# A change to a kernel

A Trainium2 kernel in raw Bass for eight cores. Each change is traced through the code before it is run; then its result is given, and at the end why.

## The inputs

From the reference program:

~~~python
D_MODEL = 1024
BATCH = 8
SEQ = 2048
DEPTH = 2
GRID_W = 64
CTX_LEN = 256
NORM_EPS = 1e-6
ROPE_BASE = 10000.0
RW_HEADS = 6
RW_HEAD_DIM = 64
RW_WIDTH = RW_HEADS * RW_HEAD_DIM
RW_DECAY_LORA = 64
RW_ICLR_LORA = 64
RW_GATE_LORA = 128
RW_GN_EPS = 64e-5
RW_IN = 3 * RW_WIDTH + 2 * RW_DECAY_LORA + 2 * RW_ICLR_LORA + RW_GATE_LORA
RW_SPLITS = (RW_WIDTH, 2 * RW_WIDTH, 3 * RW_WIDTH, 3 * RW_WIDTH + 2 * RW_DECAY_LORA,
             3 * RW_WIDTH + 2 * RW_DECAY_LORA + 2 * RW_ICLR_LORA)
HY_WIDTH = 256
HY_ORDER = 2
HY_SHORT_K = 3
HY_EMB_DIM = 33
HY_FILTER_HIDDEN = 64
HY_DECAY_TARGET = 1e-2
HY_FAST_DECAY = 0.3
HY_SLOW_DECAY = 1.5
HY_IN = (HY_ORDER + 1) * HY_WIDTH
NA_HEADS = 6
NA_HEAD_DIM = 64
NA_WIDTH = NA_HEADS * NA_HEAD_DIM
NA_WIN_ROWS = 8
NA_WIN_COLS = 16
NA_IN = 3 * NA_WIDTH
N_BRANCH = 3
GATE_IN = N_BRANCH * D_MODEL
P_IN = RW_IN + HY_IN + NA_IN + GATE_IN
IN_SPLITS = (RW_IN, RW_IN + HY_IN, RW_IN + HY_IN + NA_IN)
FF_DENSE = 2816
N_EXPERTS = 8
~~~

The reference program's inputs, by name, type and shape, before any split over the cores:

~~~text
x: float32 [8, 2048, 1024]
c: float32 [8, 1024]
ctx: float32 [8, 256, 1024]
c_ctx: float32 [1024]
ada_w: float32 [2, 1024, 6144]
ada_b: float32 [2, 6144]
norm1_g: float32 [2, 1024]
norm2_g: float32 [2, 1024]
w_in: float32 [2, 1024, 6528]
rw_shift: float32 [2, 2, 1536]
rw_w0: float32 [2, 2, 384]
rw_w2: float32 [2, 2, 64, 384]
rw_a0: float32 [2, 2, 384]
rw_a2: float32 [2, 2, 64, 384]
rw_g2: float32 [2, 128, 384]
rw_kk: float32 [2, 384]
rw_ka: float32 [2, 384]
rw_rk: float32 [2, 6, 64]
rw_gn_g: float32 [2, 384]
rw_gn_b: float32 [2, 384]
hy_conv_w: float32 [2, 3, 768]
hy_conv_b: float32 [2, 768]
hy_f_w1: float32 [2, 33, 64]
hy_f_b1: float32 [2, 64]
hy_f_w2: float32 [2, 64, 64]
hy_f_b2: float32 [2, 64]
hy_f_w3: float32 [2, 64, 1024]
hy_f_freq: float32 [2, 64]
hy_skip: float32 [2, 2, 256]
na_q_gain: float32 [2, 64]
na_k_gain: float32 [2, 64]
na_rpb: float32 [2, 6, 15, 31]
w_br_rw: float32 [2, 384, 1024]
w_br_hy: float32 [2, 256, 1024]
w_br_na: float32 [2, 384, 1024]
w_out: float32 [2, 1024, 1024]
ff_w1: float32 [1, 1024, 2816]
ff_w3: float32 [1, 1024, 2816]
ff_w2: float32 [1, 2816, 1024]
moe_router: float32 [1, 1024, 8]
moe_w1: float32 [1, 8, 1024, 3584]
moe_w3: float32 [1, 8, 1024, 3584]
moe_w2: float32 [1, 8, 3584, 1024]
~~~

## The kernel

This version passes the check below. Parts that the changes do not touch are left out, as marked.

~~~python
import math
from contextlib import ExitStack
import numpy as np
import ml_dtypes
import concourse.bass as bass
import concourse.mybir as mybir
from concourse.bass_utils import run_bass_kernel_spmd
F32 = mybir.dt.float32
BF16 = mybir.dt.bfloat16
I32 = mybir.dt.int32
ALU = mybir.AluOpType
AF = mybir.ActivationFunctionType
AX = mybir.AxisListType
D = 1024
SEQ = 2048
LC = 256
T = LC + SEQ
NT = T // 128
DEPTH = 2
GRID_W = 64
RW_W = 384
RW_IN = 1536
HY_W = 256
HY_IN = 768
NA_W = 384
NA_IN = 1152
P_IN = 6528
TOKC = P_IN - RW_IN
FF_DENSE = 2816
FF_EXPERT = 3584
NE = 8
NFB = FF_EXPERT // 512
# ... lines 33 to 40 stand in the diff
UROWS = T + 4
def urow(t):
    return 1 + t if t < LC else 3 + t
class Dep:
    __slots__ = ("w", "r")
    def __init__(self):
        self.w = None
        self.r = {}
class Locks:
    def __init__(self, items):
        self.free = list(items)
    def take(self):
        while not self.free:
            yield
        return self.free.pop(0)
    def give(self, x):
        self.free.append(x)
class Emitter:
    EPOCH = 24000
    def __init__(self, nc):
        self.nc = nc
        self.engs = {"pe": nc.tensor, "act": nc.scalar, "dve": nc.vector, "pool": nc.gpsimd, "sp": nc.sync}
        self.sems = {}
        self.epoch = {}
        self.cnt = {}
        for e in ("pe", "act", "dve", "pool"):
            self.epoch[e] = 0
            self.cnt[e] = 0
            self.sems[(e, 0)] = nc.alloc_semaphore(f"s_{e}_0")
# ... lines 70 to 103 left out
    def op(self, e, fn, reads=(), writes=()):
# ... lines 105 to 121 left out
    def group(self, fns, reads=(), writes=()):
# ... lines 123 to 142 left out
    def dma(self, q, out, in_, reads=(), writes=(), **kw):
        self._wait(q, self._collect(q, reads, writes))
        slot = self.dslot[q]
        self.dslot[q] += 1
        n = len(self.dsems[q])
        key = self.dsems[q][slot % n]
        use = slot // n
        if use > 0:
            self._wait(q, [(key, 16 * use)])
        ins = self.engs[q].dma_start(out=out, in_=in_, **kw)
        ins.then_inc(self.sems[key], 16)
        ev = (key, 16 * (use + 1))
        self.dlast[key] = ev[1]
        for d in reads:
            d.r[key] = ev[1]
        for d in writes:
            d.w = ev
            d.r = {}
        self.n_ins += 1
        return ins
    def idma(self, out, oi, in_, ii, reads=(), writes=()):
# ... lines 164 to 172 left out
        off = lambda a: None if a is None else bass.IndirectOffsetOnAxis(ap=a, axis=0)
        ins = self.engs[q].indirect_dma_start(out, off(oi), in_, off(ii))
# ... lines 175 to 209 left out
def host_constants():
# ... lines 211 to 255 left out
    for blk in range(4):
        for i in range(16):
            Pm[blk * 32 + i, blk * 32 + 16 + i] = -1.0
            Pm[blk * 32 + 16 + i, blk * 32 + i] = 1.0
# ... lines 260 to 285 left out
    c["mo_wi"] = np.ascontiguousarray(np.tile((np.arange(128)[:, None, None] + 128 * np.arange(NFB)[None, None, :]).astype(np.float32), (1, NSLOT, 1)))
    c["mo_j"] = np.ascontiguousarray(np.tile(np.arange(NSLOT, dtype=np.float32)[None, :], (128, 1)))
# ... lines 288 to 298 left out
def row_bc(ap_row, nparts=128):
    return bass.AP(ap_row.tensor, ap_row.offset, [[0, nparts]] + [list(x) for x in ap_row.ap[1:]])
class Builder:
    def __init__(self, layers=(0, 1), taps=(), inject=()):
        self.nc = nc = bass.Bass("TRN2", target_bir_lowering=False)
        self.em = Emitter(nc)
# ... lines 305 to 310 left out
        self.psall = nc.alloc_psum_tensor("psall", [128, 4096], F32)
# ... lines 312 to 315 left out
    def inp(self, name, shape, dtype=F32):
        a = self.nc.dram_tensor(name, list(shape), dtype, kind="ExternalInput").ap()
        self.I[name] = a
        return a
    def out(self, name, shape, dtype=F32):
        a = self.nc.dram_tensor(name, list(shape), dtype, kind="ExternalOutput").ap()
        self.outs[name] = a
        return a
    def scratch(self, name, shape, dtype=F32):
        return self.nc.dram_tensor(name, list(shape), dtype).ap()
    def sb(self, st, name, shape, dtype=F32):
        self.uid += 1
        return st.enter_context(self.nc.sbuf_tensor(f"{name}_{self.uid}", list(shape), dtype))
# ... lines 329 to 332 left out
    def load_const(self, st, name, dtype=F32, q="sp"):
        a = self.I[name]
        t = self.sb(st, name, list(a.shape), dtype)
# ... lines 336 to 338 left out
    def load_bc(self, st, name, row_ap, n, nparts=128):
# ... lines 340 to 343 left out
    def declare(self):
# ... lines 345 to 362 left out
        self.inp("moe_router", [1, D, NE])
        self.inp("moe_w1", [1, NE, D, FF_EXPERT]); self.inp("moe_w3", [1, NE, D, FF_EXPERT])
        self.inp("moe_w2", [1, NE, FF_EXPERT, D])
        hc = host_constants()
        for k, v in hc.items():
            self.inp(k, list(v.shape), BF16 if v.dtype == ml_dtypes.bfloat16 else F32)
# ... lines 369 to 372 left out
        self.xres = self.scratch("xres", [T, D])
# ... lines 374 to 378 left out
        self.w13c = self.scratch("w13c", [NE, NFB, 128, 2, 8, 512], BF16)
        self.w2c = self.scratch("w2c", [NE, NFB, 128, 4, D], BF16)
        self.hsort = self.scratch("hsort", [NROW, D], BF16)
        self.ysort = self.scratch("ysort", [NROW, D])
# ... lines 383 to 389 left out
    def tap(self, name, src_ap, shape, reads=()):
        if name in self.taps:
            o = self.out("tap_" + name, shape)
            self.em.dma("sp", o, src_ap, reads=list(reads))
    def res_rows(self, t):
        if self.xres_valid:
            return self.xres[t * 128:(t + 1) * 128, :]
# ... lines 397 to 401 left out
        st = self.gst
# ... lines 403 to 407 left out
        em = self.em
# ... lines 409 to 437 left out
        em = self.em
# ... lines 439 to 448 left out
        for S_, dS, _, _ in AB.values():
            self.em.op("dve", lambda e, S_=S_: e.scalar_tensor_tensor(S_[:], S_[:], 1.0, G, ALU.add, ALU.mult), reads=[dS, self.d_modv] + dG, writes=[dS])
    def rms_steps(self, X, dX, hm, dhm, hb, dhb, s0, s1, ds, A_, dA):
        em = self.em
# ... lines 453 to 458 left out
        em = self.em
# ... lines 460 to 466 left out
        em.group([lambda e, k=k: e.transpose(pb[:, k * 128:(k + 1) * 128], hb[:, k * 128:(k + 1) * 128], self.ident_b[:]) for k in range(8)],
                 reads=[dhb, self.d_ident_b], writes=[dp])
# ... lines 469 to 472 left out
    def stepper(self, makers, depth):
        state = {"active": [], "i": 0, "done": 0}
        def advance(n):
            while state["done"] < min(n, len(makers)):
                if len(state["active"]) < depth and state["i"] < len(makers):
                    state["active"].append(makers[state["i"]]()); state["i"] += 1
                for g in list(state["active"]):
# ... lines 480 to 488 left out
    def head(self, li):
        em = self.em
        with ExitStack() as st:
            P = self.dense_bufs(st)
            blks, load = self.proj_blocks(li, P)
            NX, N = 8, 4
            xt = [self.sb(st, f"xt{i}", [128, D]) for i in range(NX)]; dxt = [Dep() for _ in range(NX)]
            g = self.sb(st, "gn", [128, D]); dg = Dep()
            def ldx(t):
                em.dma("sp", xt[t % NX][:], self.res_rows(t), writes=[dxt[t % NX]])
            for t in range(NX):
                ldx(t)
# ... lines 501 to 510 left out
            def gen(t):
                b, x = t % N, t % NX
                yield from self.norm_steps(t, xt[x][:], dxt[x], hm[b][:], dhm[b], hb[b][:], dhb[b], ss[:, 2 * t:2 * t + 1], ss[:, 2 * t + 1:2 * t + 2], dss[t], AB[1 if t < 2 else 0], P["hT"], P["dhT"][t], psf)
                if t + NX < NT:
                    ldx(t + NX)
# ... lines 516 to 527 left out
    def proj_in(self, li, P, og, dog, ensure, blks, load):
        em = self.em
# ... lines 530 to 533 left out
        for bi, (c0, cn, kind) in enumerate(blks):
# ... lines 535 to 558 left out
            else:
                for t in range(NT):
# ... lines 561 to 566 left out
                    elif oi % 2:
# ... lines 568 to 574 left out
    def merge(self, li, last, st, post, singles, pairs, pre=None):
        em = self.em
        tiles = list(range(2, NT)) if last else list(range(NT))
# ... lines 578 to 596 left out
        psf, prf, inb = Locks(singles), Locks(pairs), Locks([0, 1, 2])
        def tile_gen(i, t):
# ... lines 599 to 602 left out
            m, dm, xt, dxt, mb, dmb = m_[b4], dm_[b4], xt_[b4], dxt_[b4], mb_[b4], dmb_[b4]
# ... lines 604 to 610 left out
            em.dma("act", xt[:], self.res_rows(t), reads=[self.dx[t]], writes=[dxt])
# ... lines 612 to 620 left out
            for br, (k0, k1) in enumerate(((0, 3), (3, 5), (5, 8))):
                pk = yield from prf.take()
                pr, dpr = self.psall[:, pk * 512:pk * 512 + 1024], [self.psd[pk], self.psd[pk + 1]]
                em.group([lambda e, k=k, nb=nb, pr=pr, k0=k0, k1=k1: e.matmul(pr[:, nb * 512:(nb + 1) * 512], ycT[:, k, :], wbr[:, k, nb * 512:(nb + 1) * 512], start=(k == k0), stop=(k == k1 - 1)) for nb in range(2) for k in range(k0, k1)],
                         reads=[dycT, dwbr[br]], writes=dpr)
                em.op("dve", lambda e, pr=pr, br=br: e.tensor_tensor(g[:, br, :], pr, g[:, br, :], ALU.mult), reads=dpr + [dg[br]], writes=[dg[br]])
                prf.give(pk)
# ... lines 628 to 642 left out
            pk = yield from prf.take()
            pr, dpr = self.psall[:, pk * 512:pk * 512 + 1024], [self.psd[pk], self.psd[pk + 1]]
            em.group([lambda e, k=k, nb=nb: e.matmul(pr[:, nb * 512:(nb + 1) * 512], mT[:, k, :], wo[:, k, nb * 512:(nb + 1) * 512], start=(k == 0), stop=(k == 7)) for nb in range(2) for k in range(8)],
                     reads=[dmT, dwo], writes=dpr)
            em.op("dve", lambda e: e.tensor_tensor(m[:], pr, Gt[:], ALU.mult), reads=dpr + [dG, self.d_modv], writes=[dm])
            prf.give(pk)
            em.op("dve", lambda e: e.tensor_tensor(xt[:], m[:], xt[:], ALU.add), reads=[dm, dxt], writes=[dxt])
            yield
            yield from post(i, t, xt[:], dxt, m[:], dm, mb[:], dmb, psf)
            em.dma("sp", self.xres[r0:r0 + 128, :], xt[:], reads=[dxt], writes=[self.dx[t]])
# ... lines 653 to 655 left out
    def mid(self, li):
        em = self.em
        FF, FB = FF_DENSE, 256
        nblk = FF // FB
        with ExitStack() as st:
# ... lines 661 to 668 left out
                em.dma("pool", W[b][:, 0, :, :], w1v[:, :, fb * FB:(fb + 1) * FB], writes=[P["dwx"][b]])
                em.dma("pool", W[b][:, 1, :, :], w3v[:, :, fb * FB:(fb + 1) * FB], writes=[P["dwx"][b]])
            with ExitStack() as s1:
                AB = self.load_ab(s1, li, 2, True)
                ss = self.sb(s1, "ss", [128, 2 * NT]); dss = [Dep() for _ in range(NT)]
                self.scale_ab(AB, li, 2, hT[:, 0, 0:2 * D].bitcast(F32), dhT)
                def post(i, t, X, dX, m, dm, mb, dmb, psf):
                    yield from self.norm_steps(t, X, dX, m, dm, mb, dmb, ss[:, 2 * t:2 * t + 1], ss[:, 2 * t + 1:2 * t + 2], dss[t], AB[1 if t < 2 else 0], hT, dhT[t], psf)
                def pre():
                    load13(0); load13(1)
                self.merge(li, False, s1, post, [0, 1], [2, 4, 6], pre)
            with ExitStack() as s2:
                og = [self.sb(s2, f"og{i}", [128, 512]) for i in range(8)]; dog = [Dep() for _ in range(8)]
                acc = self.sb(s2, "acc", [128, NT, D]); dacc = [Dep() for _ in range(NT)]
                w2b = [self.sb(s2, f"w2b{i}", [128, 2, D], BF16) for i in range(2)]; dw2 = [Dep(), Dep()]
                gT = self.sb(s2, "gT", [128, 2, T], BF16)
                tokblocks = [(s, min(512, T - s)) for s in range(0, T, 512)]
                dgT = [Dep() for _ in tokblocks]
                xt = [self.sb(s2, f"fxt{i}", [128, D]) for i in range(3)]; dxt = [Dep() for _ in range(3)]
                hb = [self.sb(s2, f"fhb{i}", [128, D], BF16) for i in range(3)]; dhb = [Dep() for _ in range(3)]
                ss = self.sb(s2, "fss", [128, 2 * NT]); dss = [Dep() for _ in range(NT)]
                G2 = {w: self.load_bc(s2, "G2", self.mod_row(li, w, 5), D) for w in (0, 1)}
                AB = self.load_ab(s2, li + 1, 1, True)
                self.scale_ab(AB, li + 1, 1, xt[2][:], [dxt[2]])
                P["wi"] = nblk
                blks, pload = self.proj_blocks(li + 1, P)
                def load2(fb):
                    em.dma("pool", w2b[fb % 2][:], w2v[:, fb * 2:(fb + 1) * 2, :], writes=[dw2[fb % 2]])
                si = 0
                load2(0)
                zb = self.sb(s2, "zerob", [128, 1, D], BF16); dzb = Dep()
                em.op("dve", lambda e: e.memset(zb[:], 0.0), writes=[dzb])
                for j in range(NROW // MS):
                    em.dma("act", self.hsort[j * MS:(j + 1) * MS, :].rearrange("(a p) f -> p a f", p=128), zb[:].to_broadcast([128, 4, D]), reads=[dzb], writes=[Dep()])
                def up(fb, ib):
                    nonlocal si
                    b = fb % 2
                    for s, n in tokblocks[ib:ib + 1]:
                        rd = [P["dwx"][b]] + dhT[s // 128:(s + n) // 128]
                        for fc in range(2):
                            p1, dp1 = self.psum(); p3, dp3 = self.psum()
                            for a, (pp, dpp) in enumerate(((p1, dp1), (p3, dp3))):
                                em.group([lambda e, k=k, pp=pp, a=a: e.matmul(pp[:, 0:n], W[b][:, a, k, fc * 128:(fc + 1) * 128], hT[:, k, s:s + n], start=(k == 0), stop=(k == 7)) for k in range(8)], reads=rd, writes=[dpp])
                            sb_ = og[si % 4]; dsb = dog[si % 4]; si += 1
                            em.op("act", lambda e: e.activation(sb_[:, 0:n], p1[:, 0:n], AF.Silu), reads=[dp1], writes=[dsb])
                            em.op("dve", lambda e: e.tensor_tensor(gT[:, fc, s:s + n], p3[:, 0:n], sb_[:, 0:n], ALU.mult), reads=[dp3, dsb], writes=[dgT[ib]])
                def down(fb, t):
                    b = fb % 2
                    for nb in range(2):
                        ps, dp = self.psum()
                        em.group([lambda e, fc=fc: e.matmul(ps[:], gT[:, fc, t * 128:(t + 1) * 128], w2b[b][:, fc, nb * 512:(nb + 1) * 512], start=(fc == 0), stop=(fc == 1)) for fc in range(2)], reads=[dgT[t // 4], dw2[b]], writes=[dp])
                        asl = acc[:, t, nb * 512:(nb + 1) * 512]
                        if fb == 0:
                            em.op("dve", lambda e: e.tensor_copy(asl, ps[:]), reads=[dp], writes=[dacc[t]])
                        else:
                            em.op("dve", lambda e: e.tensor_tensor(asl, ps[:], asl, ALU.add), reads=[dp, dacc[t]], writes=[dacc[t]])
                for fb in range(nblk):
                    if 1 <= fb < nblk - 1:
                        load13(fb + 1)
                    if fb == nblk - 1:
                        pload(0)
                    if fb + 1 < nblk:
                        load2(fb + 1)
                    if fb < nblk - 1:
                        for ib in range(len(tokblocks)):
# ... lines 734 to 736 left out
                def tail(t):
                    x, dx_ = xt[t % 3], dxt[t % 3]
                    a = acc[:, t, :]; da = dacc[t]
                    w = 1 if t < 2 else 0
                    em.dma("sp", x[:], self.xres[t * 128:(t + 1) * 128, :], reads=[self.dx[t]], writes=[dx_])
# ... lines 742 to 749 left out
                    em.dma("sp", self.xres[t * 128:(t + 1) * 128, :], x[:], reads=[dx_], writes=[self.dx[t]])
# ... lines 751 to 754 left out
    def run_gens(self, makers, depth):
        active = []
        i = 0
        while i < len(makers) or active:
            if len(active) < depth and i < len(makers):
                active.append(makers[i]()); i += 1
            for g in list(active):
# ... lines 762 to 765 left out
    def precast_plan(self, li):
        plan = []
        W1, W3, W2 = self.I["moe_w1"][li // 2], self.I["moe_w3"][li // 2], self.I["moe_w2"][li // 2]
        for e_ in range(NE):
# ... lines 770 to 778 left out
        for _ in range(n):
# ... lines 780 to 784 left out
    def moe(self, li):
        em = self.em
        I = self.I
        NTL = SEQ // 128
        MAGIC_BIG = 1e30
        with ExitStack() as st:
            pos_i = self.sb(st, "pos_i", [128, NTL, 2], I32); dpos = Dep()
            wts = self.sb(st, "wts", [128, NTL, 2]); dwts = Dep()
            widx = self.sb(st, "widx", [128, NSLOT, NFB], I32); dwidx = Dep()
            G2, dG2 = self.load_bc(st, "G2", self.mod_row(li, 0, 5), D)
            with ExitStack() as st2:
                hbs = self.sb(st2, "hbs", [128, NTL, D], BF16); dhbs = [Dep() for _ in range(NTL)]
                G, dG = self.load_bc(st2, "G", I["norm2_g"][li:li + 1, :], D)
                S_, dS = self.load_bc(st2, "S", self.mod_row(li, 0, 4), D)
                B_, dB = self.load_bc(st2, "Bm", self.mod_row(li, 0, 3), D)
                em.op("dve", lambda e: e.scalar_tensor_tensor(S_[:], S_[:], 1.0, G[:], ALU.add, ALU.mult), reads=[dS, dG, self.d_modv], writes=[dS])
                Rt = self.sb(st2, "Rt", [128, 8, NE]); dRt = Dep()
                em.dma("sp", Rt[:], I["moe_router"][li // 2].rearrange("(k p) e -> p k e", p=128), writes=[dRt])
                lts, dlts = self.load_const(st2, "mo_ltri", BF16)
                onesb, dones = self.load_const(st2, "mo_ones", BF16)
                jv, djv = self.load_const(st2, "mo_j")
                hmT = [self.sb(st2, f"hmT{i}", [128, 8, 128]) for i in range(2)]; dhmT = [Dep(), Dep()]
                ss = self.sb(st2, "ss", [128, 2 * NTL]); dss = [Dep() for _ in range(NTL)]
                lps, dlps = self.ps[7], self.psd[7]
                def post(i, tt, X, dX, m, dm, mb, dmb, psf):
# ... lines 810 to 824 left out
                    em.group([lambda e, k=k: e.matmul(lps[:, t * NE:(t + 1) * NE], hmT[b][:, k, :], Rt[:, k, :], start=(k == 0), stop=(k == 7)) for k in range(8)],
# ... lines 826 to 831 left out
                shp = [128, NTL, NE]
                lg = self.sb(st2, "lg", shp); eq = [self.sb(st2, f"eq{i}", shp) for i in range(2)]; l2 = self.sb(st2, "l2", shp); ex = self.sb(st2, "ex", shp)
                selb = self.sb(st2, "selb", shp, BF16); rank = self.sb(st2, "rank", shp); sec = self.sb(st2, "sec", shp)
                rio = self.sb(st2, "rio", [128, 1, NE])
                m = [self.sb(st2, f"mx{i}", [128, NTL, 1]) for i in range(2)]
                w_ = [self.sb(st2, f"w_{i}", [128, NTL, 1]) for i in range(2)]
                posf = self.sb(st2, "posf", [128, NTL, 2]); ne = self.sb(st2, "ne", [128, 1, NE]); th = self.sb(st2, "th", [128, 9, NE]); ab = self.sb(st2, "ab", [128, 2, NE]); ends = self.sb(st2, "ends", [128, 2, NE])
                off = self.sb(st2, "off", [128, 4, NE]); ejf = self.sb(st2, "ejf", [128, NSLOT]); ejb = self.sb(st2, "ejb", [128, 2, NSLOT]); tj = self.sb(st2, "tj", [128, NSLOT, NE])
                dd = Dep()
                V = lambda fn, r=(): em.op("dve", fn, reads=[dd] + list(r), writes=[dd])
                bc = lambda a: a[:].to_broadcast(shp)
                V(lambda e: e.tensor_copy(lg[:].rearrange("p t e -> p (t e)"), lps[:, 0:NTL * NE]), [dlps])
                src = lg
                for i in range(2):
                    V(lambda e, i=i, src=src: e.reduce_max(m[i][:, :, 0], src[:], AX.X))
                    V(lambda e, i=i, src=src: e.tensor_tensor(eq[i][:], src[:], bc(m[i]), ALU.is_equal))
                    if i == 0:
                        V(lambda e: e.tensor_scalar(rio[:, 0, :], jv[:, 0:NE], -1.0, 16.0, ALU.mult, ALU.add), [djv])
                    V(lambda e, i=i: e.tensor_tensor(ex[:], eq[i][:], rio[:].to_broadcast(shp), ALU.mult))
                    V(lambda e: e.reduce_max(w_[0][:, :, 0], ex[:], AX.X))
                    V(lambda e, i=i: e.tensor_tensor(eq[i][:], ex[:], bc(w_[0]), ALU.is_equal))
                    if i == 0:
                        V(lambda e: e.scalar_tensor_tensor(l2[:], eq[0][:], -MAGIC_BIG, lg[:], ALU.mult, ALU.add))
                        src = l2
                V(lambda e: e.tensor_tensor(w_[1][:], m[1][:], m[0][:], ALU.subtract))
                em.op("act", lambda e: e.activation(w_[1][:], w_[1][:], AF.Exp), reads=[dd], writes=[dd])
                V(lambda e: e.tensor_tensor(selb[:], eq[0][:], eq[1][:], ALU.add))
                ps, dp = self.psum()
                sv = selb[:].rearrange("p t e -> p (t e)")
                W_ = NTL * NE
                fns = [lambda e: e.matmul(ps[:, 0:W_], lts[:], sv, start=True, stop=False)]
                for k in range(1, NTL):
                    fns.append(lambda e, k=k: e.matmul(ps[:, k * NE:W_], onesb[:], sv[:, 0:W_ - k * NE], start=False, stop=(k == NTL - 1)))
                for k in range(NTL):
                    fns.append(lambda e, k=k: e.matmul(ps[:, W_:W_ + NE], onesb[:], sv[:, k * NE:(k + 1) * NE], start=(k == 0), stop=(k == NTL - 1)))
                em.group(fns, reads=[dd, dlts, dones], writes=[dp])
                V(lambda e: e.tensor_copy(ne[:, 0, :], ps[:, W_:W_ + NE]), [dp])
                V(lambda e: e.tensor_copy(rank[:].rearrange("p t e -> p (t e)"), ps[:, 0:W_]), [dp])
                for k in range(8):
                    V(lambda e, k=k: e.tensor_scalar(th[:, k, :], ne[:, 0, :], MH * k + 0.5, None, ALU.is_gt))
                the = th[:].rearrange("p k e -> p e k")
                V(lambda e: e.reduce_sum(ab[:, 1, :], the[:, :, 0:8], AX.X))
                V(lambda e: e.reduce_sum(ab[:, 0, :], the[:, :, 1:8:2], AX.X))
                V(lambda e: e.scalar_tensor_tensor(ab[:, 1, :], ab[:, 0, :], -2.0, ab[:, 1, :], ALU.mult, ALU.add))
                V(lambda e: e.tensor_copy(ends[:, :, 0:1], ab[:, :, 0:1]))
# ... lines 877 to 883 stand in the diff
                V(lambda e: e.tensor_tensor(off[:, 3, :], off[:, 3, :], off[:, 1, :], ALU.mult))
                V(lambda e: e.tensor_tensor(off[:, 2, :], off[:, 2, :], off[:, 3, :], ALU.add))
                V(lambda e: e.tensor_scalar(off[:, 0, :], off[:, 0, :], float(MS), None, ALU.mult))
                V(lambda e: e.tensor_scalar(off[:, 3, :], ab[:, 0, :], float(MS), None, ALU.mult))
                V(lambda e: e.tensor_tensor(off[:, 2, :], off[:, 2, :], off[:, 0, :], ALU.subtract))
                V(lambda e: e.tensor_tensor(off[:, 2, :], off[:, 2, :], off[:, 3, :], ALU.subtract))
                V(lambda e: e.tensor_tensor(sec[:], rank[:], off[:, 3:4, :].to_broadcast(shp), ALU.is_ge))
                V(lambda e: e.tensor_tensor(sec[:], sec[:], off[:, 2:3, :].to_broadcast(shp), ALU.mult))
                V(lambda e: e.tensor_tensor(rank[:], rank[:], off[:, 0:1, :].to_broadcast(shp), ALU.add))
                V(lambda e: e.tensor_tensor(rank[:], rank[:], sec[:], ALU.add))
                for i in range(2):
                    V(lambda e, i=i: e.tensor_tensor(ex[:], eq[i][:], rank[:], ALU.mult))
                    V(lambda e, i=i: e.reduce_sum(posf[:, :, i], ex[:], AX.X))
                em.op("dve", lambda e: e.tensor_copy(pos_i[:], posf[:]), reads=[dd], writes=[dpos])
                for t in range(NTL):
                    for i in range(2):
                        em.idma(self.hsort, pos_i[:, t, i:i + 1], hbs[:, t, :], None, reads=[dpos, dhbs[t], self.d_hzero], writes=[Dep()])
                j3 = jv[:].rearrange("p (j o) -> p j o", o=1).to_broadcast([128, NSLOT, NE])
                for q in range(2):
                    V(lambda e, q=q: e.tensor_tensor(tj[:], j3, ends[:, q:q + 1, :].to_broadcast([128, NSLOT, NE]), ALU.is_ge), [djv])
                    V(lambda e, q=q: e.reduce_sum(ejb[:, q, :], tj[:], AX.X))
                eb = ejb[:, 1, :]
                rev = bass.AP(eb.tensor, eb.offset + NSLOT - 1, [list(eb.ap[0]), [-1, NSA]])
                V(lambda e: e.tensor_tensor(ejf[:, 0:NSA], rev, ejb[:, 0, 0:NSA], ALU.subtract))
# ... lines 908 to 914 stand in the diff
                em.op("dve", lambda e: e.tensor_copy(widx[:], wif[:]), reads=[dwif], writes=[dwidx])
                V(lambda e: e.tensor_scalar(w_[0][:], w_[1][:], 1.0, None, ALU.add))
                V(lambda e: e.reciprocal(w_[0][:], w_[0][:]))
                em.op("dve", lambda e: e.tensor_copy(wts[:, :, 0:1], w_[0][:]), reads=[dd], writes=[dwts])
                em.op("dve", lambda e: e.tensor_tensor(wts[:, :, 1:2], w_[0][:], w_[1][:], ALU.mult), reads=[dd], writes=[dwts])
# ... lines 920 to 925 stand in the diff
            NW = 3
            w13b = [self.sb(s4, f"w13b{i}", [128, 2, 8, 512], BF16) for i in range(NW)]
            w2b = [self.sb(s4, f"w2b{i}", [128, 4, D], BF16) for i in range(NW)]
            dw13 = [Dep() for _ in range(NW)]; dw2 = [Dep() for _ in range(NW)]
            gT = [self.sb(s4, f"mgT{i}", [128, 4, MS], BF16) for i in range(2)]; dgT = [Dep(), Dep()]
            sil = [self.sb(s4, f"sil{i}", [128, MS]) for i in range(2)]; dsil = [Dep(), Dep()]
            acc = [self.sb(s4, f"macc{i}", [128, 4, D]) for i in range(2)]; dacc = [[Dep() for _ in range(8)] for _ in range(2)]
            dys = Dep(); ys = []
            w13v = self.w13c.rearrange("e f p a k n -> (e f p) (a k n)")
            w2v = self.w2c.rearrange("e f p c n -> (e f p) (c n)")
            order = []
            ia = ib = 0
            for q in range(NSLOT):
                if ib < NSB and (q + 1) * NSB >= (ib + 1) * (NSLOT - 1) and q:
                    order.append((NSA + ib, NSA * MS + ib * MH, MH)); ib += 1
                else:
                    order.append((ia, ia * MS, MS)); ia += 1
            assert ia == NSA and ib == NSB
            def load_w(blk):
                j, fb = divmod(blk, NFB)
                b = blk % NW
                ix = widx[:, order[j][0], fb:fb + 1]
                em.idma(w13b[b][:].rearrange("p a k n -> p (a k n)"), None, w13v, ix, reads=[dwidx], writes=[dw13[b]])
                em.idma(w2b[b][:].rearrange("p c n -> p (c n)"), None, w2v, ix, reads=[dwidx], writes=[dw2[b]])
            def load_rows(j):
                _, r0, n = order[j]
                em.dma("act", rows[j % 2][:, 0:n // 128, :], self.hsort[r0:r0 + n, :].rearrange("(a p) f -> p a f", p=128), reads=[], writes=[drow[j % 2]])
            def prep(j):
                b = j % 2
# ... lines 955 to 964 left out
            NBLK = NSLOT * NFB
            load_rows(0)
            for i in range(NW - 1):
# ... lines 968 to 971 left out
            def up(blk):
                nonlocal si
                j, fb = divmod(blk, NFB)
                b = blk % NW
                n = order[j][2]
                for fc in range(4):
# ... lines 978 to 983 left out
                    em.op("dve", lambda e, sb_=sb_, p3=p3, fc=fc: e.tensor_tensor(gT[blk % 2][:, fc, 0:n], p3[:, 0:n], sb_[:, 0:n], ALU.mult), reads=[dp3, dsb], writes=[dgT[blk % 2]])
            def down(blk):
                j, fb = divmod(blk, NFB)
                b = blk % NW
                A = acc[j % 2]
                _, r0, n = order[j]
                for a in range(n // 128):
                    for nb in range(2):
                        ps, dp = self.psum()
                        em.group([lambda e, fc=fc, ps=ps, a=a, nb=nb: e.matmul(ps[:], gT[blk % 2][:, fc, a * 128:(a + 1) * 128], w2b[b][:, fc, nb * 512:(nb + 1) * 512], start=(fc == 0), stop=(fc == 3)) for fc in range(4)],
                                 reads=[dgT[blk % 2], dw2[b]], writes=[dp])
                        asl = A[:, a, nb * 512:(nb + 1) * 512]
                        da = dacc[j % 2][a * 2 + nb]
                        if fb == 0:
                            em.op("act", lambda e, ps=ps, asl=asl: e.activation(asl, ps[:], AF.Copy), reads=[dp], writes=[da])
                        else:
                            em.op("dve", lambda e, ps=ps, asl=asl: e.tensor_tensor(asl, ps[:], asl, ALU.add), reads=[dp, da], writes=[da])
                    if fb == NFB - 1:
                        das = dacc[j % 2][a * 2:a * 2 + 2]
                        em.op("dve", lambda e, a=a: e.tensor_tensor(A[:, a, :], A[:, a, :], G2[:], ALU.mult), reads=das + [dG2], writes=das)
                        d_ = Dep(); ys.append(d_)
                        em.dma("act", self.ysort[r0 + a * 128:r0 + (a + 1) * 128, :], A[:, a, :], reads=das, writes=[d_])
            for blk in range(NBLK):
                j, fb = divmod(blk, NFB)
                up(blk)
                if fb == 3 and j + 1 < NSLOT:
                    prep(j + 1)
                    if j + 2 < NSLOT:
                        load_rows(j + 2)
                if blk > 0:
# ... lines 1014 to 1038 stand in the diff
        C_Q = HY_IN
        NEG = -30000.0
        with ExitStack() as st:
            qT = self.sb(st, "qT", [128, 3, T], BF16); kT = self.sb(st, "kT", [128, 3, T], BF16)
            dq = [Dep() for _ in range(NT)]; dk = [Dep() for _ in range(NT)]
            V = self.sb(st, "V", [128, NT, NA_W], BF16); dV = [Dep() for _ in range(NT)]
            gI = self.sb(st, "naI", [128, 6, 832]); gE = self.sb(st, "naE", [128, 6, 14, 64]); dgI = Dep(); dgE = Dep()
            mk = self.sb(st, "namk", [128, 64]); dmk = Dep()
            zz = self.sb(st, "nazz", [128, 256]); dzz = Dep()
            G = self.I["na_G"][li]
            iv = gI[:, :, 0:576].rearrange("p h (a c) -> p h a c", a=9)
            dctx = Dep(); dhalf = Dep()
            em.op("dve", lambda e: e.memset(gI[:, :, 576:832], 0.0), writes=[dctx])
            em.op("dve", lambda e: e.memset(zz[:], 0.0), writes=[dzz])
            em.op("dve", lambda e: e.memset(iv[0:64, :, 8, :], NEG), writes=[dhalf])
            em.op("dve", lambda e: e.memset(iv[64:128, :, 0, :], NEG), writes=[dhalf])
            for j in range(2):
                pj = slice(64 * j, 64 * j + 64)
                em.dma("act", mk[pj, :], self.I["na_mask"], writes=[dmk])
                em.dma("act", gE[pj, :, :, :], G[:, :, 1 - j:15 - j, :], writes=[dgE])
                em.dma("act", iv[pj, :, j:j + 8, :], G[:, :, 3:11, :], writes=[dgI])
            mkb = lambda n: mk[:].rearrange("p (a c) -> p a c", a=1).to_broadcast([128, n, 64])
            def bias_steps():
                for h in range(6):
                    em.op("pool", lambda e, h=h: e.tensor_tensor(iv[:, h, :, :], iv[:, h, :, :], mkb(9), ALU.add), reads=[dgI, dmk, dhalf], writes=[dgI])
                    em.op("pool", lambda e, h=h: e.tensor_tensor(gE[:, h, :, :], gE[:, h, :, :], mkb(14), ALU.add), reads=[dgE, dmk], writes=[dgE])
                    yield
            gain = self.sb(st, "nagain", [128, 2, 64]); dgain = Dep()
            for j in range(2):
# ... lines 1068 to 1112 left out
            def prep_b(t):
# ... lines 1114 to 1117 left out
                em.op("dve", lambda e: e.tensor_tensor(j12(qkr[q][:]), j12(qkr[q][:]), ssm[:, t, :].rearrange("p (j o) -> p j o", o=1).to_broadcast([128, 12, 64]), ALU.mult), reads=[dqkr[q], dssm[t]], writes=[dqkr[q]])
                yield
                for qk in range(2):
                    em.op("pool", lambda e, qk=qk: e.tensor_tensor(j12(qkb[b][:])[:, qk * 6:qk * 6 + 6, :], j12(qkr[q][:])[:, qk * 6:qk * 6 + 6, :], gain[:, qk:qk + 1, :].to_broadcast([128, 6, 64]), ALU.mult),
# ... lines 1122 to 1145 left out
            def unit(u, g, h, qt, r0, a0, row0):
                need = [0, 1] if r0 is None else [0, 1, qt] + list(range(2 + r0 // 2, 2 + r0 // 2 + (5 if a0 is None else 4)))
# ... lines 1148 to 1181 left out
                elif a0 is None:
# ... lines 1183 to 1210 left out
                if h == 5:
# ... lines 1212 to 1214 left out
                    em.op("dve", lambda e: e.tensor_tensor(orow[gg][:], O[:, 0:384].rearrange("p (h v) -> p h v", h=6), sm[gg][:].to_broadcast([128, 6, 64]), ALU.mult), reads=[dO, dsm[gg]], writes=[dorow[gg]])
# ... lines 1216 to 1243 left out
    def hyena_seq(self, li, n, tag, tok0):
        em = self.em
# ... lines 1246 to 1250 left out
        with ExitStack() as st:
# ... lines 1252 to 1260 left out
            with ExitStack() as st2:
                w1 = self.sb(st2, "hyw1", [33, 64]); w2 = self.sb(st2, "hyw2", [64, 64]); w3 = self.sb(st2, "hyw3", [64, 1024]); dw = Dep()
                zT = self.sb(st2, "hyzT", [33, n]); dz = Dep()
                em.dma("sp", zT[:], I["hyz_" + tag], writes=[dz])
                em.dma("sp", w1[:], I["hy_f_w1"][li], writes=[dw]); em.dma("sp", w2[:], I["hy_f_w2"][li], writes=[dw]); em.dma("sp", w3[:], I["hy_f_w3"][li], writes=[dw])
                cols = self.sb(st2, "hycols", [64, 8]); dc = Dep()
                for j, nm in enumerate(("hy_f_freq", "hy_f_b1", "hy_f_b2")):
                    em.dma("sp", cols[:, j:j + 1], I[nm][li:li + 1, :].rearrange("o n -> n o"), writes=[dc], allow_slow_non_contiguous=True)
                dec = self.sb(st2, "hydec", [128, npc, 256]); ddec = Dep()
                em.dma("sp", dec[:], I["hydec_" + tag], writes=[ddec])
                ones, dones = self.load_const(st2, "ones_f")
# ... lines 1272 to 1274 left out
                h1T = self.sb(st2, "h1T", [64, n]); h2T = self.sb(st2, "h2T", [64, n])
                dh1 = [Dep() for _ in range(nb_)]; dh2 = [Dep() for _ in range(nb_)]
                NA_ = 3
                arg = [self.sb(st2, f"hyarg{i}", [64, 512]) for i in range(NA_)]; t1 = [self.sb(st2, f"hyt1{i}", [64, 512]) for i in range(NA_)]
                darg = [Dep() for _ in range(NA_)]; dt1 = [Dep() for _ in range(NA_)]
                ai = [0]
                def mlp(i):
                    s = i * 512
                    m = min(512, n - s)
                    for (wm, kk_, src, dsrc, dst, ddst, bcol) in ((w1, 33, zT, dz, h1T, dh1[i], 3), (w2, 64, h1T, dh1[i], h2T, dh2[i], 4)):
# ... lines 1285 to 1290 left out
                        em.op("dve", lambda e: e.tensor_scalar(T_[:, 0:m], A_[:, 0:m], PI, -2 * PI, ALU.is_gt, ALU.mult), reads=[dA], writes=[dT_])
# ... lines 1292 to 1299 left out
                he = self.sb(st2, "hye", [128, npc, 512], BF16); ho = self.sb(st2, "hyo", [128, npc, 512], BF16); dhe = [Dep() for _ in range(npc)]
                NF = 3
                hF = [self.sb(st2, f"hF{i}", [128, 1024]) for i in range(NF)]; dhF = [Dep() for _ in range(NF)]
                ab = [self.sb(st2, f"hyabs{i}", [128, 1024]) for i in range(NF)]; dab = [Dep() for _ in range(NF)]
                self.ps_n = 6
                pl = [(self.ps[6], self.psd[6]), (self.ps[7], self.psd[7])]
                def filt(pc):
                    b = pc % NF
                    pss = [self.psum(), self.psum()]
                    for blk in range(2):
                        ps, dp = pss[blk]
                        em.op("pe", lambda e, ps=ps, blk=blk: e.matmul(ps[:], h2T[:, pc * 128:(pc + 1) * 128], w3[:, blk * 512:(blk + 1) * 512], start=True, stop=True), reads=[dh2[pc * 128 // 512], dw], writes=[dp])
                    yield
                    for blk in range(2):
                        ps, dp = pss[blk]
                        em.op("dve", lambda e, ps=ps, blk=blk: e.tensor_tensor(hF[b][:, blk * 512:(blk + 1) * 512].rearrange("p (a c) -> p a c", a=2), ps[:].rearrange("p (a c) -> p a c", a=2),
                                                                             dec[:, pc:pc + 1, :].to_broadcast([128, 2, 256]), ALU.mult), reads=[dp, ddec], writes=[dhF[b]])
# ... lines 1317 to 1324 left out
                    em.op("dve", lambda e: e.tensor_tensor(o3(ho[:, pc, :]), hv[:, :, 0, :], hv[:, :, 1, :], ALU.subtract), reads=[dhF[b]], writes=[dhe[pc]])
                    yield
                    for blk in range(2):
                        em.op("pe", lambda e, blk=blk: e.matmul(pl[blk][0][:], ones[:], ab[b][:, blk * 512:(blk + 1) * 512], start=(pc == 0), stop=(pc == npc - 1)), reads=[dab[b], dones], writes=[pl[blk][1]])
                    yield
                tb = [[self.sb(st2, f"tb{i}{j}", [128, npc, 128], BF16) for j in range(2)] for i in range(2)]
# ... lines 1331 to 1342 left out
                ta = [self.sb(st2, f"hyta{i}", [128, 2, 512]) for i in range(2)]; dta = [Dep(), Dep()]
                self.ps_n = 8
                for fc in range(nc_):
# ... lines 1346 to 1352 left out
                    for j in range(2):
# ... lines 1354 to 1356 left out
                        for img, op in ((0, ALU.add), (1, ALU.subtract)):
# ... lines 1358 to 1362 left out
            zb = self.sb(st, "hyzb", [128, npc, HY_W], BF16); dzb = [Dep() for _ in range(npc)]
            xg = [self.sb(st, f"hyxg{i}", [128, npc, HY_W]) for i in range(2)]; dxg = [Dep(), Dep()]
            yT = self.sb(st, "hyyT", [128, 2, n], BF16); dyT = Dep()
            with ExitStack() as st3:
                raw = [self.sb(st3, f"hyraw{i}", [128, n]) for i in range(2)]; draw = [Dep(), Dep()]
                cT = [self.sb(st3, f"hycT{i}", [128, 2, nq]) for i in range(2)]; dcT = [Dep(), Dep()]
                def strm(ct):
# ... lines 1370 to 1375 left out
                    ev = lambda a, k: R[:, a:a + 2 * k - 1:2] if False else bass.AP(R[:].tensor, R[:].offset + a, [list(R[:].ap[0]), [2, k]])
                    od = lambda a, k: bass.AP(R[:].tensor, R[:].offset + a, [list(R[:].ap[0]), [-2, k]])
# ... lines 1378 to 1385 left out
                    for t0 in range(0, npc, 4):
# ... lines 1387 to 1396 left out
                        if s == 0:
                            em.op("pool", lambda e, t0=t0, k=k: e.tensor_copy(zb[:, t0:t0 + k, hf * 128:(hf + 1) * 128], z[:, t0:t0 + k, hf * 128:(hf + 1) * 128]), reads=dd, writes=dzb[t0:t0 + k])
# ... lines 1399 to 1412 left out
            def fwd(o, fc):
# ... lines 1414 to 1416 left out
                for (tab, ps, dp) in ((Ct, pP, dP), (St, pQ, dQ)):
                    em.group([lambda e, tab=tab, ps=ps, c=c: e.matmul(ps[:].rearrange("p (a c) -> p a c", a=2), tab[:, c, fc * 128:(fc + 1) * 128], zz2(zb, c), start=(c == 0), stop=(c == nc_ - 1)) for c in range(nc_)],
                             reads=[dT] + dzb, writes=[dp])
# ... lines 1420 to 1425 left out
                D(T["Xm"][:], T["dXm"], pP[:], T["qs"][:], ALU.subtract, [dP, T["dqs"]])
# ... lines 1427 to 1432 left out
                D(T["Y0"][:, L], T["dY0"], T["a1"][:, L], T["a1"][:, R_], ALU.subtract, [T["da1"]])
                D(T["Y0"][:, R_], T["dY0"], T["a2"][:, L], T["a2"][:, R_], ALU.add, [T["da2"]])
                D(T["Yc"][:, L], T["dYc"], T["b1"][:, L], T["b1"][:, R_], ALU.add, [T["db1"]])
                D(T["Yc"][:, R_], T["dYc"], T["b2"][:, L], T["b2"][:, R_], ALU.subtract, [T["db2"]])
# ... lines 1437 to 1439 left out
                D(GB[:, fc, R_], dG[fc], T["Y0"][:, L], T["Yc"][:, L], ALU.subtract, rd)
                D(GA[:, fc, R_], dG[fc], T["Y0"][:, R_], T["Yc"][:, R_], ALU.subtract, rd)
                yield
            def inv(o, tc):
# ... lines 1444 to 1449 left out
                bc = lambda t_: t_[:, o:o + 1, :].to_broadcast([128, 2, 256])
# ... lines 1451 to 1455 left out
                if o == 0:
                    em.op("dve", lambda e: e.tensor_tensor(zt, pa2[b][:], zz2(xg[o], tc), ALU.mult), reads=[dpa2[b], dxg[o]], writes=dz2)
                    yield
                    em.op("act", lambda e: e.activation(zz2(zb, tc), zt, AF.Copy), reads=dz2, writes=[dzb[tc], dzb[nc_ + tc]])
# ... lines 1460 to 1477 left out
    def rwkv(self, li, last):
        em = self.em
# ... lines 1480 to 1484 left out
        with ExitStack() as st:
# ... lines 1486 to 1503 left out
            with ExitStack() as sw:
# ... lines 1505 to 1509 left out
                for i in range(3):
# ... lines 1511 to 1513 left out
                    if i < 2:
                        em.op("dve", lambda e, i=i, x=x, y=y: e.tensor_tensor(y[:], x[:], wp[i][:], ALU.subtract), reads=[dx_, dwp[i]], writes=[dy_])
# ... lines 1516 to 1527 left out
            with ExitStack() as sb_:
# ... lines 1529 to 1538 left out
                    em.dma("sp", rw[:], U[tile * 128:(tile + 1) * 128, :], reads=[self.d_urw], writes=[dr])
# ... lines 1540 to 1576 left out
                for hp in range(3):
                    for t0 in range(0, NT, 4):
                        nb = min(4, NT - t0)
                        ps, dp = self.psum()
                        em.group([lambda e, ps=ps, t=t, t0=t0, hp=hp, j=j: e.matmul(ps[64 * j:64 * j + 64, (t - t0) * 128:(t - t0 + 1) * 128], rn4[:, t, hp, j:j + 1].to_broadcast([128, 64]), self.ident_f[:], start=True, stop=True)
# ... lines 1582 to 1611 left out
            tiles_of = [list(range(NT)), [1, 0] + list(range(NT - 1, 1, -1))]
            HJ = [(hp, j) for hp in range(3) for j in range(2)]
            js = [slice(0, 64), slice(64, 128)]
            def F(d, ti):
# ... lines 1616 to 1620 left out
                off = 1 if d == 0 else 0
# ... lines 1622 to 1642 left out
                em.op("act", lambda e: e.activation(Ei[:, :, :, off:off + 64], PF[:, 0:384].rearrange("p (h c t) -> p h c t", h=3, c=2), AF.Exp, scale=-CD), reads=[dPF], writes=[dEi])
# ... lines 1644 to 1668 left out
                em.op("dve", lambda e: e.tensor_tensor(p4(o["AR"][b][:, :, :, 64:128]), hct(r_[:, :, tk]), Ei[:, :, :, off:off + 64], ALU.mult), reads=[dr_, dEi], writes=[o["dAR"][b]])
# ... lines 1670 to 1681 left out
            def indep(d, ci):
# ... lines 1683 to 1702 left out
                em.op("pool", lambda e: e.tensor_tensor(R[:], MB3[:, :, 0:64], id2[:].rearrange("p (a t) -> p a t", a=1).to_broadcast([128, 3, 64]), ALU.add), reads=[dIt, did2], writes=[dR])
# ... lines 1704 to 1731 left out
            def chain(d, ci):
# ... lines 1733 to 1766 left out
                gC = o["gC"][b][:, c, :, :].to_broadcast([128, 3, 64])
# ... lines 1768 to 1789 left out
            for s_ in range(-4, NCH + 1):
# ... lines 1791 to 1802 left out
                for _ in range(7):
                    for g in list(live):
# ... lines 1805 to 1824 left out
            bcv = lambda ap: ap.to_broadcast([128, G, 64])
            em.op("dve", lambda e: e.reduce_sum(st_[:, 0, :, 0], yf, AX.X), reads=[dya] + dy, writes=[dst_])
            em.op("dve", lambda e: e.tensor_scalar(st_[:, 0, :, 0], st_[:, 0, :, 0], 1.0 / 64, None, ALU.mult), reads=[dst_], writes=[dst_])
            em.op("dve", lambda e: e.tensor_tensor(yf, yf, bcv(st_[:, 0, :, :]), ALU.subtract), reads=[dst_, dya], writes=[dya])
# ... lines 1829 to 1837 left out
            for q, al in ((0, ALU.mult), (1, ALU.add)):
                em.op("dve", lambda e, q=q, al=al: e.tensor_tensor(y3, y3, gnb[:, q:q + 1, :, :].rearrange("p o h v -> p o (h v)").to_broadcast([128, NCH, 192]), al), reads=[dgn, dya], writes=[dya])
# ... lines 1840 to 1897 left out
def kernel(**inputs):
# ... lines 1899 to 1902 left out
    res = run_bass_kernel_spmd(nc, in_maps, core_ids=list(range(8)))
    return np.stack([np.asarray(res.results[b]["y"]) for b in range(8)], axis=0).astype(np.float32)
~~~

## The check

Each version is built for the chip and then run in the instruction-level simulator with its race detector on. The run must end, and the outputs must be finite and agree with the reference within bounds. A version can fail by a data race, a semaphore race, a deadlock, NaN or inf, wrong values, a read of memory that it has not written, or a refusal by the build. The simulator fills memory that was never written with NaN and refuses most reads of bytes that still belong to an earlier tile.

## Change 1, to the kernel above

~~~diff
--- before.py
+++ after.py
@@ -33,8 +33,8 @@
 MS = 512
 MH = MS // 2
 NUNIT = (2 * SEQ + NE * (MH - 1)) // MH
-NSA = NUNIT // 2
 NSLOT = (NUNIT + NE) // 2
+NSA = NUNIT - NSLOT
 NSB = NSLOT - NSA
 NROW = NSA * MS + NSB * MH
 EPS = 1e-6
@@ -877,7 +877,7 @@
                 for q in range(1, NE):
                     V(lambda e, q=q: e.tensor_tensor(ends[:, :, q:q + 1], ends[:, :, q - 1:q], ab[:, :, q:q + 1], ALU.add))
                 V(lambda e: e.tensor_tensor(off[:, 0:2, :], ends[:], ab[:], ALU.subtract))
-                V(lambda e: e.tensor_scalar(off[:, 2, :], off[:, 1, :], float(MH), float(NSA * MS), ALU.mult, ALU.add))
+                V(lambda e: e.tensor_scalar(off[:, 2, :], off[:, 1, :], -float(MH), float(NSA * MS + (NSB - 1) * MH), ALU.mult, ALU.add))
                 V(lambda e: e.tensor_scalar(off[:, 3, :], off[:, 1, :], -float(MS), float((NSLOT - 1) * MS), ALU.mult, ALU.add))
                 V(lambda e: e.tensor_tensor(off[:, 3, :], off[:, 3, :], off[:, 2, :], ALU.subtract))
                 V(lambda e: e.tensor_scalar(off[:, 1, :], off[:, 1, :], NSB - 0.5, None, ALU.is_gt))
@@ -908,7 +908,15 @@
                 V(lambda e: e.tensor_scalar(tj[:, 0:NSA, 0], ejb[:, 0, 0:NSA], NE - 0.5, None, ALU.is_gt))
                 V(lambda e: e.tensor_tensor(ejf[:, 0:NSA], ejf[:, 0:NSA], tj[:, 0:NSA, 0], ALU.mult))
                 V(lambda e: e.tensor_tensor(ejf[:, 0:NSA], ejf[:, 0:NSA], ejb[:, 0, 0:NSA], ALU.add))
-                V(lambda e: e.tensor_copy(ejf[:, NSA:NSLOT], ejb[:, 1, 0:NSB]))
+                NP2 = (NSB + 1) // 2
+                pr = self.sb(st2, "pr", [128, 3, NP2, 2])
+                V(lambda e: e.tensor_copy(pr[:, 0, :, :], ejb[:, 0, NSA:NSA + NP2].rearrange("p (j o) -> p j o", o=1).to_broadcast([128, NP2, 2])))
+                prf = lambda i: pr[:, i, :, :].rearrange("p j o -> p (j o)")[:, 0:NSB]
+                rev2 = bass.AP(eb.tensor, eb.offset + NSB - 1, [list(eb.ap[0]), [-1, NSB]])
+                V(lambda e: e.tensor_tensor(prf(1), rev2, prf(0), ALU.subtract))
+                V(lambda e: e.tensor_scalar(prf(2), prf(0), NE - 0.5, None, ALU.is_gt))
+                V(lambda e: e.tensor_tensor(prf(1), prf(1), prf(2), ALU.mult))
+                V(lambda e: e.tensor_tensor(ejf[:, NSA:NSLOT], prf(0), prf(1), ALU.add))
                 V(lambda e: e.tensor_scalar(ejf[:], ejf[:], float(NE - 1), None, ALU.min))
                 wif, dwif = self.load_const(st2, "mo_wi")
                 em.op("dve", lambda e: e.scalar_tensor_tensor(wif[:], ejf[:].rearrange("p (j o) -> p j o", o=1).to_broadcast([128, NSLOT, NFB]), float(NFB * 128), wif[:], ALU.mult, ALU.add), reads=[dd, dwif], writes=[dwif])
@@ -920,6 +928,10 @@
                 self.ps_n = 8
                 em.barrier()
             em._wait("pool", em.bg_events())
+            NX, NG = 12, 8
+            xt = [self.sb(st, f"fxt{i}", [128, D]) for i in range(NX)]; dxt = [Dep() for _ in range(NX)]
+            def ldx(t):
+                em.dma("sp", xt[t % NX][:], self.xres[(t + 2) * 128:(t + 3) * 128, :], writes=[dxt[t % NX]])
             s4 = ExitStack()
             rows = [self.sb(s4, f"mrow{i}", [128, 4, D], BF16) for i in range(2)]; drow = [Dep(), Dep()]
             hTs = [self.sb(s4, f"mhT{i}", [128, 8, MS], BF16) for i in range(2)]; dhTs = [Dep(), Dep()]
@@ -1014,25 +1026,22 @@
                     down(blk - 1)
                 if blk + NW - 1 < NBLK:
                     load_w(blk + NW - 1)
+                elif blk + NW - 1 == NBLK:
+                    for t in range(NX):
+                        ldx(t)
             down(NBLK - 1)
             em.barrier()
             s4.close()
-            NG = 8
-            xt = [self.sb(st, f"fxt{i}", [128, D]) for i in range(NG)]; dxt = [Dep() for _ in range(NG)]
             ga = [self.sb(st, f"mga{i}", [128, 2, D]) for i in range(NG)]; dga = [[Dep(), Dep()] for _ in range(NG)]
-            def ldx(t):
-                em.dma("sp", xt[t % NG][:], self.xres[(t + 2) * 128:(t + 3) * 128, :], writes=[dxt[t % NG]])
-            for t in range(NG):
-                ldx(t)
             for t in range(NTL):
-                b = g = t % NG
+                b, g = t % NX, t % NG
                 for i in range(2):
                     em.idma(ga[g][:, i, :], None, self.ysort, pos_i[:, t, i:i + 1], reads=[dpos], writes=[dga[g][i]])
                 em.op("dve", lambda e, g=g, b=b, t=t: e.scalar_tensor_tensor(xt[b][:], ga[g][:, 0, :], wts[:, t, 0:1], xt[b][:], ALU.mult, ALU.add), reads=[dga[g][0], dwts, dxt[b]], writes=[dxt[b]])
                 em.op("dve", lambda e, g=g, b=b, t=t: e.scalar_tensor_tensor(xt[b][:], ga[g][:, 1, :], wts[:, t, 1:2], xt[b][:], ALU.mult, ALU.add), reads=[dga[g][1], dwts, dxt[b]], writes=[dxt[b]])
                 em.dma("act", self.y[t * 128:(t + 1) * 128, :], xt[b][:], reads=[dxt[b]], writes=[Dep()])
-                if t + NG < NTL:
-                    ldx(t + NG)
+                if t + NX < NTL:
+                    ldx(t + NX)
             em.barrier()
     def na(self, li, last):
         em = self.em
~~~

### Trace

**Step 1. The hunks in order.**
- Constants: `NSLOT` is computed first, then `NSA = NUNIT - NSLOT`. This feeds `NSB`, `NROW`, the `hsort`/`ysort` shapes, `order` and the row offsets.
- `off[:, 2, :]`: half units now count down from the last half slot.
- `ejf[:, NSA:NSLOT]`: a new SBUF tile `pr`, views `prf`, and a reversed view `rev2` of `ejb`.
- `xt` (12 tiles) and `ldx` move ahead of `s4`, so they are resident during the expert loop.
- Tail: the first `ldx` calls are issued at `blk + NW - 1 == NBLK`. The combine loop uses `t % NX` for `xt` and `t % NG` for `ga`.

**Step 2. The numbers.** `NUNIT = (4096 + 8*255)//256 = 6136//256 = 23`, and `NSLOT = 31//2 = 15`. Before: `NSA = 11`, `NSB = 4`, `NROW = 5632 + 1024 = 6656`. After: `NSA = 8`, `NSB = 7`, `NROW = 4096 + 1792 = 5888`. `mo_wi` and `widx` depend on `NSLOT` and `NFB`, which keep their values.

**Step 3. Do the rows fit?** Per expert, `ab[:, 0]` is the count A of 512-row pieces and `ab[:, 1]` is the odd half. With u units in all, 2·ΣA + B = u ≤ 23, so ΣA ≤ 11. Pieces 8, 9 and 10 start at rows 4096, 4608 and 5120, covering half slots 0 to 5 in pairs. Half unit b starts at `5632 - 256*b`: b=0 at 5632, b=3 at 4864, b=6 at 4096. For ΣA = 8+x, 2x + B ≤ 7, so pairs from the front and halves from the back do not meet. For b=7, `is_gt` with 6.5 gives 1, and the row becomes 7168 − 3584 = 3584, full slot 7. B = 8 forces ΣA ≤ 7, so slot 7 is free. The later subtractions of `off[:, 0]` and `off[:, 3]` leave half start plus rank minus 512·A. The placement is sound.

**Step 4. Does each slot get the right expert?** `rev` covers `ejb[1]` entries 14 down to 7 for slots 0 to 7, so slot 7 takes b=7, which matches. `NP2 = 4`, so `pr[:, 0]` holds `ejb[0]` entries 8 to 11, each twice, all inside 15. The first seven are used. Slot j=6 takes entry 11, and since ΣA ≤ 11 that count is 8. `prf(2)` is then 1 and the sum becomes `rev2[6] = ejb[1][0]`, the owner of b=0. For j=0 with ΣA=9, entry 8 is below 8, the mask is 0, and the pair's expert stays. `min` with 7 handles unused slots. The seven elements of `prf(i)` are a contiguous run, and every new instruction is a one- or two-input SBUF operation starting at partition 0. They go through `V`, which reads and writes `dd`, so each waits for its predecessor. `pr[:, 0]` is written before `prf(0)` is read, and the unused eighth entry is not read elsewhere. Nothing fails here.

**Step 5. The slot order.** The test is `(q + 1) * 7 >= (ib + 1) * 14`. At q=0 the final `and q` blocks it; q=1 gives 14 ≥ 14, a half; q=2 gives 21 ≥ 28, false; q=7 gives 56 ≥ 56, a half; q=13 gives 98 ≥ 98, the seventh half. Evens q=0 to 14 give eight full slots. `assert ia == NSA and ib == NSB` holds. The seventh half's entry is `(14, 4096 + 6*256, 256)`, that is rows 5632 to 5887.

**Step 6. Who writes `hsort` before it is read?** There are two printed writers. The scatter `em.idma(self.hsort, pos_i[...])` writes only rows that hold tokens. The zero fill in `mid` is `for j in range(NROW // MS)` over `self.hsort[j * MS:(j + 1) * MS, :]`. Before, 6656//512 = 13 exactly, so all rows were filled. Now 5888//512 = 11: j=0 covers 0 to 511, j=5 covers 2560 to 3071, j=10 covers 5120 to 5631. Rows 5632 to 5887 get no zeros.

Could the scatter fill them all? Those 256 rows are exactly half slot 6, which by step 3 holds only b=0. That expert puts its remainder of 1 to 256 tokens there. Unless the remainder is exactly 256, a tail stays unwritten; with B=0 the whole slot does. Only a coincidence of counts would fill it.

**Step 7. Who reads it?** `load_rows` runs for every j, including q=13: `self.hsort[r0:r0 + n, :]` with r0=5632, n=256. `rows[1]` would take in the tail, which is NaN in the simulator. `prep` is left out, so how it transposes is not seen, but `up` must consume this slot's columns through `n = order[j][2] = 256`. If the load let it through, the PE products, the Silu, `gT`, then `acc` and `ysort` would all take NaN in at least the padding tokens. No printed line masks them. The final gather picks only `pos_i` rows, so padding NaN might not reach `y` if the transpose keeps tokens separate; NaN still turns up on the way, and the check names that as a failure.

**Step 8. SBUF for the moved `xt`.** In `s4`, bytes per partition: rows 16384, hTs 16384, w13b 49152, w2b 24576, gT 8192, sil 4096, acc 32768; sum 151552. In `st`: 128 + 128 + 420 + 4096 = 4772. `xt` is 12·4096 = 49152. Total 205476, against the roughly 208 KiB (212992) the Trainium skill's SBUF page leaves after the descriptor scratch. That leaves about 7,400 bytes for the residents of `gst`, whose full list is left out. The two identities take 768 bytes. No overflow is shown.

**Step 9. The early `ldx`.** NBLK = 105, so it runs once, at blk = 103, for t=0 to 11. The `em.barrier()` ending the routing phase stands between the merge's `xres` stores and these loads; its body is left out. `xt` shares no bytes with `s4`, being allocated in `st` and live. The combine at t=0 to 3 issues `ldx(12..15)` into `xt[0..3]` after the `y` stores recorded in `dxt[b]`, and the `dma` method collects writers and readers before issue. `ga[g]` with g = t % 8 is guarded by `dga` in the same way. At t=8, b=8 and g=0, and each instruction receives both as defaults. Orders close.

**Step 10. Weighing.** Placement, expert tables and slot order hold. The one failure found is the zero fill, which rounds 11.5 blocks down to 11 and leaves the last half slot's padding unwritten. It does not depend on schedule, only on the remainder not being exactly 256. The root is an unwritten DRAM read, but the simulator's stated treatment of such memory is a NaN fill, so the expected report is NaN during the expert phase. An allocation refusal is a lesser risk, and a pass is possible only if NaN in discarded rows goes unnoticed.

Verdict before the run: it produces NaN or inf (chance of passing: 8 in 100).

### Result

The version produced NaN or inf.

~~~text
NonfiniteError: hsort has 124928 nan elements, 47.65625%
~~~

## Trying a fix

Step 6 found this fault. The message's percentage implies a 262144-element read, 256 rows of `hsort`; 124928 nan elements are 122 of them, the last half slot's padding. The zero fill must cover rows 5632 to 5887; mending its loop keeps the new `NSA` and `NROW`.

~~~diff
--- before.py
+++ after.py
@@ -699,6 +699,6 @@
                 zb = self.sb(s2, "zerob", [128, 1, D], BF16); dzb = Dep()
                 em.op("dve", lambda e: e.memset(zb[:], 0.0), writes=[dzb])
-                for j in range(NROW // MS):
-                    em.dma("act", self.hsort[j * MS:(j + 1) * MS, :].rearrange("(a p) f -> p a f", p=128), zb[:].to_broadcast([128, 4, D]), reads=[dzb], writes=[Dep()])
+                for j in range(0, NROW, MS):
+                    em.dma("act", self.hsort[j:min(j + MS, NROW), :].rearrange("(a p) f -> p a f", p=128), zb[:].to_broadcast([128, min(4, (NROW - j) // 128), D]), reads=[dzb], writes=[Dep()])
                 def up(fb, ib):
                     nonlocal si
~~~

The loop now makes 12 fills: eleven of 512 rows and one of 256 at row 5632, with a broadcast of 2 to match. Every row of `hsort` is then written before the scatter. No SBUF is added, and the build already accepted the moved `xt`. What remains open is the end of the expert loop, the early `ldx` and the final values, which the failing run may not have reached; the placement arithmetic checks out, so a pass is likely. Chance of passing: 91 in 100.

The patched version passed the check.

The run confirms that the patched fill lets the check pass with finite and agreeing outputs; the patched version was not run on a chip. The patch cures the fault: the last half slot's rows are written with zeros before they are loaded. It adds no ordering and gives up no part of the change. That the fills land before the scatter rests on the `em.barrier()` calls between them; the patch does not touch these, and the passing run reported no race. `NROW // MS` stands at no other printed place.

## Why change 1 failed

The rule comes from the code and the stated check: every row that a slot loads must have been written, and the simulator fills memory never written with NaN. Before the change `NROW` was 6656 = 13 × 512, so the floor in the fill's trip count lost nothing.

On a chip (not run) those rows would hold whatever DRAM held. Only `pos_i` rows are gathered, but most of `prep` is left out, so whether a stale NaN could reach another token stays open.

The trace in hindsight. The verdict was right, and by the true cause. Steps 6 and 7 decided it: the first found the unwritten tail, the second the load that reads it.

Step 5 has a false reason: "at q=0 the final `and q` blocks it". There (0 + 1) × 7 = 7 is below 14, so the comparison already fails; the order it derives is correct. Step 10's "a pass is possible only if NaN in discarded rows goes unnoticed" leaves out the remainder of exactly 256 that step 6 names, with which no unwritten row would be loaded.

The failing run settles that the remainder was not 256 and that the NaN is caught in `hsort` itself. The patched version keeps the new placement, tables and early `ldx`, so its pass settles the space doubt in step 8, which rested on an unprinted resident list. Step 9 relied on an unprinted barrier body, and the pass shows no fault there. The runs showed no second fault.

To carry over. When a change alters the size of a scratch tensor or how it is divided into slots, recompute the extent of every loop that fills it, above all one that rounds down, and check that every row a slot loads is still written first.
